# A change to a kernel

A Trainium2 kernel in raw Bass. Each change is traced through the code before it is run; then its result is given, and at the end why.

## The inputs

From the reference program:

~~~python
D_MODEL = 1024
BATCH = 1
SEQ = 1024
DEPTH = 1
DEC_BATCH = 8
DEC_SEQ = 8
PAST_LEN = 256
PAGE_SIZE = 128
BRANCH_W = D_MODEL // 2
GLA_H = 4
GLA_DK = BRANCH_W // (2 * GLA_H)
GLA_DV = BRANCH_W // GLA_H
GLA_LR = 16
GLA_TAU = 16.0
GLA_CHUNK = 64
FOX_HD = 64
FOX_H = BRANCH_W // FOX_HD
FOX_QBLK = 128
CONV_D = BRANCH_W
CONV_W = 3
N_BRANCH = 3
N_EXPERTS = 16
N_GROUPS = 4
EXP_PER_GROUP = N_EXPERTS // N_GROUPS
TOP_K = 2
D_EXPERT = D_MODEL // 4
LN_EPS = 1e-5
DEEPNORM_ALPHA = (2 * DEPTH) ** 0.25
DEEPNORM_BETA = (8 * DEPTH) ** -0.25
IN_SPLITS = (
    ('gla_q', GLA_H * GLA_DK), ('gla_k', GLA_H * GLA_DK), ('gla_v', GLA_H * GLA_DV),
    ('gla_a', GLA_LR), ('gla_r', GLA_H * GLA_DV),
    ('fox_q', FOX_H * FOX_HD), ('fox_k', FOX_H * FOX_HD), ('fox_v', FOX_H * FOX_HD),
    ('fox_f', FOX_H),
    ('conv_b', CONV_D), ('conv_c', CONV_D), ('conv_h', CONV_D),
    ('gate', N_BRANCH * D_MODEL),
)
D_IN = sum(n for _, n in IN_SPLITS)
~~~

The reference program's inputs, by name, type and shape:

~~~text
x_prompt: float32 [1, 1024, 1024]
x_sample: float32 [8, 8, 1024]
cache_fox_k: float32 [1, 20, 128, 8, 64]
cache_fox_v: float32 [1, 20, 128, 8, 64]
cache_fox_logf: float32 [1, 20, 128, 8]
state_gla: float32 [1, 8, 4, 64, 128]
state_conv: float32 [1, 8, 2, 512]
page_table: int32 [8, 2]
w_in: float32 [1, 1024, 7704]
w_gla_a2: float32 [1, 16, 256]
b_gla_a: float32 [1, 256]
gla_norm_g: float32 [1, 512]
b_fox_f: float32 [1, 8]
conv_w: float32 [1, 3, 512]
w_branch: float32 [1, 3, 512, 1024]
w_out: float32 [1, 1024, 1024]
ln1_g: float32 [1, 1024]
ln1_b: float32 [1, 1024]
w_router: float32 [1024, 16]
b_router: float32 [16]
w_e_gate: float32 [1, 16, 1024, 256]
w_e_up: float32 [1, 16, 1024, 256]
w_e_down: float32 [1, 16, 256, 1024]
ln2_g: float32 [1, 1024]
ln2_b: float32 [1, 1024]
~~~

## The kernel

This version passes the check below. Parts that the changes do not touch are left out, as marked.

~~~python
from contextlib import ExitStack
import concourse.bass as bass
import numpy as np
from concourse import mybir
F32 = mybir.dt.float32
F32R = mybir.dt.float32r
I32 = mybir.dt.int32
U32 = mybir.dt.uint32
BF16 = mybir.dt.bfloat16
ALU = mybir.AluOpType
ACT = mybir.ActivationFunctionType
X = mybir.AxisListType.X
D = 1024
KC = D // 128
SEQ = 1024
DB, DT = 8, 8
TOK = SEQ + DB * DT
BW = 512
H_GLA, DK, DV = 4, 64, 128
LR = 16
H_FOX, HD = 8, 64
CHUNK = 64
PAGE = 128
NPAGE = 2
# ... lines 25 to 33 left out
BIG = 1.0e30
class Chain:
    def __init__(self, eng, sem, start=0):
        self.eng, self.sem, self.n = eng, sem, start
# ... lines 38 to 44 left out
    last = [n for n in nums if n + 1 not in nums]
# ... lines 46 to 56 left out
SLAB = 3 * KC * 128
# ... lines 58 to 69 left out
def stage_front(nc, sh):
# ... lines 71 to 112 left out
    with ExitStack() as ctx:
        def sb(name, shape, dt=F32):
            return ctx.enter_context(nc.sbuf_tensor("fr_" + name, shape, dt))
        def sem(name):
            return sh.sem("fr_" + name)
# ... lines 118 to 120 left out
        S = sh.slab_raw[:, RW * W1:RW * W1 + 4 * 2 * DV].rearrange("p (b n) -> p b n", b=4)
# ... lines 122 to 127 left out
        T = sb("T", [128, 3, TOK])
        sg = T[:, 0, 0:768].rearrange("p (b n) -> p b n", b=2)
        rows = T[0:19, 1, 0:BW]
        late = T[:, 1:3, :].rearrange("p a n -> p (a n)")
# ... lines 132 to 134 left out
        z, logf, a = kend[0:H_FOX, :], y[0:H_FOX, :], u[0:H_FOX, 0:TOK]
# ... lines 136 to 138 left out
        qz = sb("qz", [128, 9 * 64])
# ... lines 140 to 164 left out
        POOL_DONE = 8 + 3 + 3 + 5
        sh.front = Shared()
        sh.front.x_in = x_in
        sh.front.units, sh.front.chunks, sh.front.bank2 = (unit_mm, len(units)), (ol_ready, len(chunk)), (b2_free, len(bank2))
        sh.front.unit_free = [(unit_free[i], len(range(i, len(units), 2))) for i in range(2)]
        sh.front.o_st = [(o_st[r], 32 * (len(chunk) // RO)) for r in range(RO)]
        sh.front.gla_st, sh.front.c_st, sh.front.s0_new, sh.front.o_out = (gla_st, 16 * 8), (c_st, 32), (s0_new, 8), (o_out, 2 * NT)
# ... lines 172 to 332 left out
            def transpose_rows():
                eng.wait_ge(c_in, 96)
                eng.wait_ge(x_tail, 2 * NT)
                for c in range(4):
                    mm = eng.transpose(sh.ps[:, 2, 32 * c:32 * c + 19], rows[:, 128 * c:128 * c + 128], sh.ident[0:19, 0:19])
                mm.then_inc(b2_mm, 1)
# ... lines 339 to 814 left out
            def normalise(p):
                eng.wait_ge(o_out, NT * (p + 1))
                eng.tensor_scalar(ss[:, :], ss[:, :], 1.0 / DV, EPS, ALU.mult, ALU.add).then_inc(ss_ready, 1)
                eng.wait_ge(root_ready, p + 1)
                ch(eng.reciprocal(rstd[:, :], ss[:, :]))
                ov = v[:, p].rearrange("p t (h n) -> p (t h) n", h=2)
                eng.tensor_tensor(ov[:, 0:16], ov[:, 0:16], rstd[:, 0:16].unsqueeze(2).broadcast_to([128, 16, DV]), ALU.mult)
                eng.tensor_tensor(ov[0:64, 16:18], ov[0:64, 16:18], rstd[0:64, 16:18].unsqueeze(2).broadcast_to([64, 2, DV]),
                                  ALU.mult).then_inc(on_ready, 1)
# ... lines 824 to 906 left out
def stage_fox(nc, sh):
# ... lines 908 to 911 left out
    with ExitStack() as ctx:
        def sb(name, shape, dt=F32):
            return ctx.enter_context(nc.sbuf_tensor("fx_" + name, shape, dt))
        def sem(name):
            return sh.sem("fx_" + name)
# ... lines 917 to 925 left out
        P, PT = sb("P", [128, 3, SEQ]), sb("PT", [128, 2, 8, 128])
# ... lines 927 to 940 left out
        sh.fox = Shared()
        sh.fox.pv_done, sh.fox.oT_lo, sh.fox.v_st, sh.fox.k_st = (
            (pv_done, 2 * NQ), (oT_lo, NQ), (v_st, 32), (k_st, 32 * 4))
        sh.fox.o_st = [(o_st[i], 32 * (NQ // 2)) for i in range(2)]
# ... lines 945 to 959 left out
        def last(table, Q, h=None):
# ... lines 961 to 965 left out
        def s_bank(Q, h, c):
            return 1 + 2 * (s_no[Q, c] % 2) + h
# ... lines 968 to 1024 left out
        def _(eng):
# ... lines 1026 to 1075 left out
            def transpose_keys(p, g):
                C = k_chunk[p, g]
                eng.wait_ge(unit_free, kq_unit(p, 0, g) + 1)
                if C >= 2:
                    eng.wait_ge(pt_out, C - 1)
                for i in range(3):
                    m = 128 if 3 * g + i < 8 else 64
                    mm = eng.transpose(sh.ps[0:m, 5 + C % 2, 128 * i:128 * i + 128],
                                       kT[:, g % 2, 128 * i:128 * i + m], sh.ident[:, :])
                mm.then_inc(p_tr, 1)
            def scores(Q):
                p, qt = divmod(Q, 8)
                eng.wait_ge(tails, 6 * p + 3 + (qt // 3 if Q else 2) + 1)
                at = slice(128 * qt, 128 * qt + 128)
# ... lines 1090 to 1105 left out
            def transpose_probs(Q, h):
                I = 2 * Q + h
                eng.wait_ge(p_ready, I + 1)
                for c in range(n_chunk(Q)):
                    C = chunk_no[Q, h, c]
                    if C >= 2:
                        eng.wait_ge(pt_out, C - 1)
                    for t in range(4 * c, min(4 * c + 4, Q % 8 + 1)):
                        mm = eng.transpose(sh.ps[:, 5 + C % 2, 128 * (t % 4):128 * (t % 4) + 128],
                                           P[:, I % 3, 128 * t:128 * t + 128], sh.ident[:, :])
                    mm.then_inc(p_tr, 1)
            def weigh_values(Q):
                p, qt = divmod(Q, 8)
                if Q >= 1:
                    eng.wait_ge(oT_lo, Q)
                eng.wait_ge(pt_out, last(chunk_no, Q, 1) + 1)
                for t in range(qt + 1):
                    for h in range(2):
                        mm = eng.matmul(oT[64 * h:64 * h + 64, :], v[:, t, 64 * (2 * p + h):64 * (2 * p + h) + 64],
                                        PT[:, h, t, :], start=(t == 0), stop=(t == qt), skip_group_check=True)
                        if t == qt:
                            mm.then_inc(pv_done, 1)
# ... lines 1128 to 1150 left out
        def _(eng):
# ... lines 1152 to 1172 left out
            def place_keys(p, g):
                n = kq_unit(p, 0, g)
                t0, tn = GROUPS[g]
                pn = min(tn, SEQ - t0)
                raw = copy_out(p, 0, g)
                if p >= 2:
                    eng.wait_ge(s_mm, last(s_no, 8 * (p - 2) + 7) + 1)
                eng.wait_ge(unit_free, n + 1)
                eng.activation(kh[:, p % 2, t0:t0 + pn], raw[:, 0:pn], ACT.Copy).then_inc(k_head, 1)
                if g == 2:
                    eng.activation(sh.kTs[:, p, :], raw[:, pn:tn], ACT.Copy)
# ... lines 1184 to 1221 left out
            def exponent(Q, h):
                I, kn = 2 * Q + h, 128 * (Q % 8 + 1)
                eng.wait_ge(s_out, last(out_no, Q, h) + 1)
                eng.activation(P[:, I % 3, 0:kn], P[:, I % 3, 0:kn], ACT.Exp, scale=-1.0,
                               bias=low[:, I % 4, n_chunk(Q) - 1:n_chunk(Q)],
                               accum_out=rsum[:, Q % 4, h:h + 1]).then_inc(exp_done, 1)
            def place_probs(Q, h):
                if Q >= 1:
                    eng.wait_ge(pv_done, 2 * (Q - 1) + h + 1)
                for c in range(n_chunk(Q)):
                    C = chunk_no[Q, h, c]
                    eng.wait_ge(p_tr, C + 1)
                    nt = min(4, Q % 8 + 1 - 4 * c)
                    eng.activation(PT[:, h, 4 * c:4 * c + nt, :].rearrange("p t n -> p (t n)"),
                                   sh.ps[:, 5 + C % 2, 0:128 * nt], ACT.Copy).then_inc(pt_out, 1)
# ... lines 1237 to 1291 left out
        def _(eng):
# ... lines 1293 to 1328 left out
            def normalise(Q, h):
                I, kn = 2 * Q + h, 128 * (Q % 8 + 1)
                eng.wait_ge(exp_done, I + 1)
                ch(eng.reciprocal(rinv[:, I % 4:I % 4 + 1], rsum[:, Q % 4, h:h + 1]))
                eng.tensor_scalar(P[:, I % 3, 0:kn], P[:, I % 3, 0:kn], rinv[:, I % 4:I % 4 + 1], None,
                                  ALU.mult).then_inc(p_ready, 1)
# ... lines 1335 to 1388 left out
def head_gates(sh, eng, n):
    raw, hi, _lo = weight_views(sh, 2, 12)
    ks = gate_part(n)
    eng.wait_ge(sh.g_loaded, 32 * (n + 1) if n < 8 else 256 + 64 * (n - 7))
    eng.activation(hi[:, n % 2, :, ks], raw[:, :, ks], ACT.Copy, scale=gate_scale(n)).then_inc(sh.g_head, 1)
# ... lines 1394 to 1397 left out
    eng.scalar_tensor_tensor(out=lo[:, n % 2, :, ks], in0=raw[:, :, ks], scalar=gate_scale(n), in1=f32(hi[:, n % 2, :, ks]),
                             op0=ALU.mult, op1=ALU.subtract).then_inc(sh.g_split, 1)
# ... lines 1400 to 1415 left out
def m_count(t, part=1):
    return t + 1 + 3 * part
def out_m_heads(sh, eng, t, ks=slice(0, KC)):
    at = slice(128 * t, min(128 * t + 128, TOK))
    eng.activation(sh.xh[:, ks, at], sh.m[:, ks, at], ACT.Copy).then_inc(sh.m_head, 1)
def out_m_tails(sh, eng, t, ks=slice(0, KC), part=1):
    at = slice(128 * t, min(128 * t + 128, TOK))
    eng.wait_ge(sh.m_head, m_count(t, part))
    eng.tensor_tensor(sh.xl[:, ks, at], sh.m[:, ks, at], f32(sh.xh[:, ks, at]), ALU.subtract).then_inc(sh.m_tail, 1)
def stage_gates(nc, sh):
    UJ = 24
    NP = DB * NPAGE
    R = 2 * DB * DT
    PAST = NPAGE * PAGE
# ... lines 1430 to 1435 stand in the diff
        def sem(name):
# ... lines 1437 to 1463 stand in the diff
        sh.gates = Shared()
# ... lines 1465 to 1482 stand in the diff
        def _(eng):
            ch = Chain(eng, pool_s)
            ch(eng.memset(after[:, :], 1.0))
# ... lines 1486 to 1506 stand in the diff
                if i == 10:
                    eng.wait_ge(k_tr, 11)
                n = page(eng, i)
# ... lines 1510 to 1516 stand in the diff
                if i >= RK:
                    eng.wait_ge(k_tr, i - RK + 1)
                n = page(eng, i)
                eng.dma_start(kp(i), sh.cache_fox_k[0, bass.ds(n, 1)].rearrange("o s h d -> (o s) (h d)")
# ... lines 1521 to 1527 stand in the diff
                    eng.dma_start(f32(dst[:, :, :]), src[j].rearrange("(k p) n -> p k n", p=128)).then_inc(o_in, 16)
            eng.wait_ge(*sh.fox.v_st)
            eng.wait_ge(*sh.fox.pv_done)
            for i in range(NP):
                n = load_page(i)
# ... lines 1533 to 1539 stand in the diff
            eng.wait_ge(pv_mm, 4)
            load_branch(0)
            eng.wait_ge(oT_lo, 2)
            for dst, src in ((sh.oT_hi, soh), (sh.oT_lo, sol)):
                eng.dma_start(dst[1, :, SEQ:TOK].rearrange("(c p) n -> p c n", p=128), f32(src[:, :, :])).then_inc(stored, 16)
            for n in range(5, 9):
                load_gates(sh, eng, n)
            eng.wait_ge(stored, 32)
# ... lines 1548 to 1551 left out
                for s in range(2, 5 if j == 1 else 4):
                    load_gates(sh, eng, 4 * j + 4 + s)
# ... lines 1554 to 1561 stand in the diff
                u, part = divmod(n, 4)
                if part == 0:
# ... lines 1564 to 1569 left out
                    if u == 7:
                        eng.wait_ge(*sh.fox.oT_lo)
                    if u >= 8:
                        eng.wait_ge(sg_ready, u - 1)
                mm = gate_quarter(sh, eng, sh.ps[:, gate_bank(0, u), :], u, part)
                if part == 3:
                    mm.then_inc(gate_mm, 1)
            def gate_pieces(a, b):
                for n in range(a, b):
                    gate_piece(n)
            def transpose_keys(i):
                eng.wait_ge(k_in[i % RK], 16 * (i // RK + 1))
                if i >= 2:
                    eng.wait_ge(k_out, i - 1)
                for p in range(4):
# ... lines 1585 to 1652 stand in the diff
                    v = 3 * (2 * s + c) + g
                    if j > 0 or v >= 4:
# ... lines 1655 to 1666 left out
            def branch(j, s, c):
                if s == 0 and c == 0:
# ... lines 1669 to 1707 stand in the diff
                    branch(0, s, c)
            eng.wait_ge(oT_lo, 2)
# ... lines 1710 to 1718 left out
        def _(eng):
            def first_gate(u):
# ... lines 1721 to 1775 stand in the diff
                for p in range(4):
                    mm = eng.activation(soh[r, p, :].rearrange("p (b t) -> p b t", b=DB), o[r, p, :, h, :], ACT.Copy)
                mm.then_inc(oT_hi, 1)
            first_gate(20)
            first_gate(21)
            head_gates(sh, eng, 4)
            first_gate(22)
            first_gate(23)
            eng.wait_ge(stored, 32)
            head_gates(sh, eng, 5)
# ... lines 1786 to 1788 left out
            for j in (1, 2):
                for s in range(4):
# ... lines 1791 to 1798 left out
                    elif s == 2:
                        eng.wait_ge(br_mm, UJ * j + 6 * s + 6)
                        eng.wait_ge(sh.pre_in, 16)
                        eng.activation(sh.slab_hi[:, 0:SLAB], sh.slab_raw[:, :], ACT.Copy).then_inc(sh.pre_head, 1)
# ... lines 1803 to 1808 left out
        @block.vector
        def _(eng):
# ... lines 1811 to 1829 stand in the diff
                ch(eng.reciprocal(rinv[:, p:p + 1], rsum[:, p:p + 1]))
                eng.tensor_scalar(P[:, p % 2, :], P[:, p % 2, :], rinv[:, p:p + 1], None, ALU.mult).then_inc(p_ready, 1)
            def place_new(p):
# ... lines 1833 to 1839 stand in the diff
                eng.wait_ge(br_mm, v + 1)
                eng.scalar_tensor_tensor(out=sh.m[:, fb, t0:t0 + tn], in0=sh.m[:, fb, t0:t0 + tn], scalar=1.0,
                                         in1=sh.ps[:, branch_bank(v), 0:tn], op0=ALU.add, op1=ALU.mult).then_inc(m_done, 1)
            def accumulate(j, v):
                fb, (t0, tn) = v // 3, GROUPS[v % 3]
# ... lines 1845 to 1849 left out
                eng.tensor_tensor(sh.m[:, fb, t0:t0 + tn], sh.m[:, fb, t0:t0 + tn], sg[:, v % 4, 0:tn],
                                  ALU.add).then_inc(m_done, 1)
            ch(eng.memset(qbd[:, :, :, :, :], 0.0))
            for h in range(2):
# ... lines 1854 to 1887 stand in the diff
                r = slice(64 * h, 64 * h + 64)
                for p in range(4):
                    last = eng.tensor_tensor(sol[r, p, :].rearrange("p (b t) -> p b t", b=DB), o[r, p, :, h, :],
                                             f32(soh[r, p, :]).rearrange("p (b t) -> p b t", b=DB), ALU.subtract)
                last.then_inc(oT_lo, 1)
# ... lines 1893 to 1931 left out
    ch(eng.reduce_max(best, value, axis=X))
    if n == 1:
        ch(eng.scalar_tensor_tensor(out=out, in0=value, scalar=best, in1=desc, op0=ALU.is_equal, op1=ALU.mult))
# ... lines 1935 to 1939 left out
def pick_two(sh, eng, ch, c, ts):
# ... lines 1941 to 1944 left out
    at = 0
# ... lines 1946 to 1954 left out
    ch(eng.scalar_tensor_tensor(out=pm, in0=sh.oh1[:, ts, :], scalar=-4.0, in1=pm, op0=ALU.mult, op1=ALU.add))
    first_max(sh, eng, ch, c, ts, pm, sh.v2[:, ts], sh.oh2[:, ts, :], NE)
def stage_out(nc, sh):
    TB = 3
    with ExitStack() as ctx:
        def sb(name, shape, dt=F32):
            return ctx.enter_context(nc.sbuf_tensor("wo_" + name, shape, dt))
        def sem(name):
            return sh.sem("wo_" + name)
        w_raw = sb("w_raw", [128, KC - TB, D])
        KS = 2 * SLAB // D
        part = [t[:, :].rearrange("p (k n) -> p k n", k=KS) for t in (sh.slab_hi, sh.slab_lo)]
# ... lines 1967 to 1984 left out
        sh.early.desc = sb("desc", [128, NE])
        stored = [sh.dma_sem(f"wo_stored{i}") for i in range(TB)]
        sh.rows_stored = [(stored[i], stores_done(NT // TB, i)) for i in range(TB)]
# ... lines 1988 to 2098 left out
        def _(eng):
# ... lines 2100 to 2111 left out
            def exponent(i, ts):
                eng.wait_ge(exp_in, i + 1)
                eng.activation(sh.early.e[:, ts, :], sh.early.e[:, ts, :], ACT.Exp).then_inc(exp_out, 1)
# ... lines 2115 to 2146 left out
        def _(eng):
# ... lines 2148 to 2192 left out
            def normalise(t):
# ... lines 2194 to 2238 left out
NTILE = (2 * TOK - NE) // 128 + NE
WC = 2048
RGU, RDN, RX, RY = 3, 2, 4, 2
def routing(nc, sh, ctx, mo):
    def sb(name, shape, dt=F32):
        return ctx.enter_context(nc.sbuf_tensor("rt_" + name, shape, dt))
    def sem(name):
        return ctx.enter_context(nc.semaphore("rt_" + name))
# ... lines 2247 to 2250 left out
    last = slice(NT - 1, NT)
# ... lines 2252 to 2259 left out
    base = sb("base", [128, NE, NT])
    before_, ones = sb("before", [128, 128]), sb("ones", [128, 128])
# ... lines 2262 to 2268 left out
    late = mo.y[:, :, :].rearrange("p a n -> p (a n)")
    in_blk = late[:, 0:N2 * NTILE].rearrange("p (s n) -> p s n", s=N2)
    found, own = sb("found", [128, NTILE], I32), sb("own", [128, 1])
    (pool_s, dve_s, act_s, exp_in, oh_ready, r_mm, slots_ready, slots_mm) = (sem(n) for n in (
        "pool", "dve", "act", "exp_in", "oh_ready", "r_mm", "slots_ready", "slots_mm"))
    quarters = [slice(0, 5), slice(5, NT), slice(NT, NT + 5), slice(NT + 5, 2 * NT)]
    POOL_DONE = 14
# ... lines 2276 to 2298 left out
        def exponent(eng):
            eng.wait_ge(exp_in, 1)
            eng.activation(c8.e[:, last, :], c8.e[:, last, :], ACT.Exp).then_inc(act_s, 1)
# ... lines 2302 to 2384 left out
def stage_experts(nc, sh):
    with ExitStack() as ctx:
        def sb(name, shape, dt=F32):
            return ctx.enter_context(nc.sbuf_tensor("mo_" + name, shape, dt))
        def sem(name):
            return ctx.enter_context(nc.semaphore("mo_" + name))
# ... lines 2391 to 2402 left out
        mo.eid, mo.after = sb("eid", [128, 1], I32), sb("after", [1, NE], I32)
# ... lines 2404 to 2688 left out
        def _(eng):
# ... lines 2690 to 2757 left out
            def normalise(t):
                c = slice(t, t + 1)
                eng.wait_ge(mean_ready, t + 1)
                eng.wait_ge(t_in[t], 16)
                ch(eng.scalar_tensor_tensor(out=y[:, t % 2, :], in0=total(t), scalar=negmean[:, c], in1=gb,
                                            op0=ALU.add, op1=ALU.mult))
                eng.wait_ge(std_ready, t + 1)
                ch(eng.reciprocal(rstd[:, c], std[:, c]))
                eng.scalar_tensor_tensor(out=total(t), in0=y[:, t % 2, :], scalar=rstd[:, c], in1=bb,
                                         op0=ALU.mult, op1=ALU.add).then_inc(o_ready, 1)
# ... lines 2768 to 2773 left out
def build(nc, ins, outs, upto=99):
    sh = Shared()
    sh.x_prompt = ins["x_prompt"]
    sh.x_sample = ins["x_sample"]
    sh.cache_fox_k = ins["cache_fox_k"]
    sh.cache_fox_v = ins["cache_fox_v"]
    sh.cache_fox_logf = ins["cache_fox_logf"]
    sh.state_gla = ins["state_gla"]
    sh.state_conv = ins["state_conv"]
    sh.page_table = ins["page_table"]
    sh.w_in = ins["w_in"]
    sh.w_gla_a2 = ins["w_gla_a2"]
    sh.b_gla_a = ins["b_gla_a"]
    sh.gla_norm_g = ins["gla_norm_g"]
    sh.b_fox_f = ins["b_fox_f"]
    sh.conv_w = ins["conv_w"]
    sh.w_branch = ins["w_branch"]
    sh.w_out = ins["w_out"]
    sh.ln1_g = ins["ln1_g"]
    sh.ln1_b = ins["ln1_b"]
    sh.w_router = ins["w_router"]
    sh.b_router = ins["b_router"]
    sh.w_e_gate = ins["w_e_gate"]
    sh.w_e_up = ins["w_e_up"]
    sh.w_e_down = ins["w_e_down"]
    sh.ln2_g = ins["ln2_g"]
    sh.ln2_b = ins["ln2_b"]
    sh.y_prompt = outs["y_prompt"]
    sh.y_sample = outs["y_sample"]
    sh.prompt_fox_k = outs["prompt_fox_k"]
    sh.prompt_fox_v = outs["prompt_fox_v"]
    sh.prompt_fox_logf = outs["prompt_fox_logf"]
    sh.prompt_gla = outs["prompt_gla"]
    sh.prompt_conv = outs["prompt_conv"]
    sh.sample_fox_k = outs["sample_fox_k"]
    sh.sample_fox_v = outs["sample_fox_v"]
    sh.sample_fox_logf = outs["sample_fox_logf"]
    sh.sample_gla = outs["sample_gla"]
    sh.sample_conv = outs["sample_conv"]
    sh.oT_hi = nc.dram_tensor("oT_hi", [3, BW, TOK], F32, kind="Internal").ap()
    sh.oT_lo = nc.dram_tensor("oT_lo", [3, BW, TOK], F32, kind="Internal").ap()
    sh.x1_dram = nc.dram_tensor("x1_dram", [128 + TOK, D], F32, kind="Internal").ap()
    sh.acc_dram = nc.dram_tensor("acc_dram", [128 + TOK, D], F32, kind="Internal").ap()
    sh.c_dram = nc.dram_tensor("c_dram", [4, H_FOX, TOK], F32, kind="Internal").ap()
    with ExitStack() as ctx:
        def sb(name, shape, dt=F32):
            return ctx.enter_context(nc.sbuf_tensor(name, shape, dt))
        sems, used = ctx.enter_context(ExitStack()), []
        def sem(name):
            used.append(sems.enter_context(nc.semaphore(name)))
            return used[-1]
        sh.sem = sem
        sh.dma_sem = lambda name: ctx.enter_context(nc.semaphore(name))
        sh.ps = ctx.enter_context(nc.psum_tensor("ps", [128, 8, 512], F32))
        sh.ident = sb("ident", [128, 128])
        sh.fox_w_in = [sem("fox_w_in0"), sem("fox_w_in1")]
        sh.fox_head, sh.fox_tail = sem("fox_head"), sem("fox_tail")
        sh.gate_mm, sh.sg_ready = sem("gate_mm"), sem("sg_ready")
        sh.half_head, sh.half_tail = sem("half_head"), sem("half_tail")
        sh.g_loaded, sh.g_head, sh.g_split = sem("g_loaded"), sem("g_head"), sem("g_split")
        sh.pre_in, sh.pre_head, sh.pre_tail = sem("pre_in"), sem("pre_head"), sem("pre_tail")
        sh.m_head, sh.m_tail = sem("m_head"), sem("m_tail")
        sh.lg = sb("lg", [128, NT, NE])
        sh.oh1, sh.oh2 = sh.ps[:, 0, 0:NT * NE].rearrange("p (t e) -> p t e", e=NE), sh.lg
        sh.v1, sh.v2 = (sh.ps[:, 0, NT * (NE + i):NT * (NE + i) + NT] for i in range(2))
# ... lines 2839 to 2844 stand in the diff
            stage_front(nc, sh)
            sh.heads = dense.enter_context(nc.sbuf_tensor("heads", [128, D], F32))
            sh.qs, sh.kTs = (sh.heads[:, 256 * i:256 * i + 256].rearrange("p (c n) -> p c n", c=4) for i in range(2))
            sh.vs = sh.heads[0:DB * DT, 512:1024]
            sh.pages = dense.enter_context(nc.sbuf_tensor("pages", [1, DB * NPAGE], I32))
            with ExitStack() as over:
                sh.early = choice_space(nc, over, "ch_")
            with ExitStack() as over:
                sh.m = over.enter_context(nc.sbuf_tensor("m", [128, KC, TOK], F32))
# ... lines 2854 to 2856 left out
            dense.enter_context(nc.sbuf_tensor("m_space", [128, KC, TOK], F32))
# ... lines 2858 to 2883 left out
    for name, shape in _OUTS:
# ... lines 2885 to 2888 left out
~~~

## The check

Each version is built for the chip and then run in the instruction-level simulator with its race detector on. The run must end, and the outputs must be finite and agree with the reference within bounds. A version can fail by a data race, a semaphore race, a deadlock, NaN or inf, wrong values, a read of memory that it has not written, or a refusal by the build. The simulator fills memory that was never written with NaN and refuses most reads of bytes that still belong to an earlier tile.

## Change 1, to the kernel above

~~~diff
--- before.py
+++ after.py
@@ -1430,6 +1430,7 @@
     KN = PAST + DB * DT
     RK = 4
     FIRST = 30
+    SEL = DB * H_FOX + DT + H_FOX
     with ExitStack() as ctx:
         def sb(name, shape, dt=F32):
             return ctx.enter_context(nc.sbuf_tensor("gt_" + name, shape, dt))
@@ -1437,27 +1438,29 @@
             return sh.sem("gt_" + name)
         w_raw, w_hi, w_lo = weight_views(sh, 2, 12)
         with ExitStack() as pages:
-            lf, cneg, v_pages = (pages.enter_context(nc.sbuf_tensor("gt_" + n, shape, F32)) for n, shape in (
-                ("lf", [128, DB, NPAGE, H_FOX]), ("cneg", [H_FOX, DB * DT]), ("vp", [128, NP, BW])))
+            lf, v_pages = (pages.enter_context(nc.sbuf_tensor("gt_" + n, shape, F32)) for n, shape in (
+                ("lf", [128, NPAGE, DB, H_FOX]), ("vp", [128, NP, BW])))
         oh, ol = sb("oh", [128, 4, TOK], F32R), sb("ol", [128, 4, TOK], F32R)
         sg = sb("sg", [128, 4, 384])
         mx, nm, rsum, rinv = (sb(n, [128, 4]) for n in ("mx", "nm", "rsum", "rinv"))
         flat = sg[:, :, :].rearrange("p a n -> p (a n)")
-        KT = flat[:, 0:1024].rearrange("p (b c n) -> p b c n", b=2, c=4)
-        PT = flat[:, 1024:1536].rearrange("p (b g n) -> p b g n", b=2, g=NPAGE)
+        PT = flat[:, 0:1024].rearrange("p (b g j c s n) -> p b g j c s n", b=2, g=NPAGE, j=2, c=4, s=2)
+        rows = flat[:, 1024:1280].rearrange("p (b n) -> p b n", b=2)
+        PTn = flat[0:DB * DT, 1280:1536].rearrange("p (b n) -> p b n", b=2)
         spare = [w_raw[:, c, 8:12, :].rearrange("p k n -> p (k n)") for c in range(2)]
         qbd = spare[0].rearrange("p (c b h t) -> p c b h t", c=4, b=DB, h=2)
-        selh = spare[1][0:H_FOX, :].rearrange("p (c n) -> p c n", c=4)
+        sel = spare[1][0:SEL, :].rearrange("p (c n) -> p c n", c=4)
         soh, sol = (w[:, 1, 0, 8:10, :].rearrange("p k n -> p (k n)").rearrange("p (c n) -> p c n", c=4) for w in (w_hi, w_lo))
         late = [sh.m[:, fb, :] for fb in range(8)]
-        after, ones, at = late[5][:, 0:128], late[5][:, 128:256], late[5][:, 256:384].rearrange("p (i h) -> p i h", h=H_FOX)
-        tsel, bsel = late[5][0:DT, 384:512], late[5][0:DB, 512:640]
-        tmask, bmask = late[5][0:DT, 640:704], late[5][0:DB, 704:768]
+        after, ones = late[5][:, 0:128], late[5][:, 128:256]
+        bias = late[5][0:SEL, 768:768 + KN]
         P = late[6][:, 0:2 * KN].rearrange("p (b n) -> p b n", b=2)
-        ST = late[7][:, 0:512].rearrange("p (b i h t) -> p b i h t", b=2, i=NP, h=2)
-        PTn = late[7][0:DB * DT, 512:768].rearrange("p (b n) -> p b n", b=2)
+        qz = late[7][:, 0:1024].rearrange("p (c j b s n) -> p c j b s n", c=4, j=2, b=4, s=2)
+        def KT(i):
+            at = SLAB + 2 * SLAB * (i % DB // 4) + 12 * 128 * (i % 4) + 8 * 128
+            return sh.slabs[:, at:at + 512].rearrange("p (c n) -> p c n", c=4)
         def kp(i):
-            return late[7 - i % RK // 2][:, BW * (i % 2):BW * (i % 2) + BW]
+            return late[(4, 6)[i % RK // 2]][:, BW * (i % 2):BW * (i % 2) + BW]
         def vp(i):
             return v_pages[:, i, :]
         split = sh.g_split
@@ -1465,18 +1468,24 @@
         gate_mm, sg_ready = sh.gate_mm, sh.sg_ready
         (o_in, br_mm, mul_done, m_done) = (sem(n) for n in ("o_in", "br_mm", "mul_done", "m_done"))
         sh.gates.br_mm, sh.gates.m_done = (br_mm, 3 * UJ), (m_done, 3 * UJ)
-        (pool_s, dve_s, lf_in, k_tr, k_out, a_mm, st_mm, st_out, s_mm, nm_ready, exp_done, p_ready,
-         p_tr, pt_out, pn_out, pv_mm, oT_hi, oT_lo, stored, q_ready) = (sem(n) for n in (
-             "pool", "dve", "lf_in", "k_tr", "k_out", "a_mm", "st_mm", "st_out", "s_mm",
-             "nm_ready", "exp_done", "p_ready", "p_tr", "pt_out", "pn_out", "pv_mm", "oT_hi", "oT_lo", "stored", "q_ready"))
+        (pool_s, dve_s, lf_in, k_tr, k_out, past_mm, s_mm, nm_ready, exp_done, p_ready,
+         p_tr, pt_out, pn_out, pv_mm, row_out, row_tr, oT_hi, oT_lo, stored, score_in) = (sem(n) for n in (
+             "pool", "dve", "lf_in", "k_tr", "k_out", "past_mm", "s_mm", "nm_ready", "exp_done",
+             "p_ready", "p_tr", "pt_out", "pn_out", "pv_mm", "row_out", "row_tr", "oT_hi", "oT_lo", "stored", "score_in"))
         k_in = [sem(f"k_in{i}") for i in range(RK)]
         v_in = sh.dma_sem("gt_v_in")
         block = sh.block
         last_page = sh.cache_fox_k.shape[1] - 1
         def page(eng, i):
-            return eng.value_load(sh.pages[0:1, i:i + 1], min_val=0, max_val=last_page)
+            g, b = divmod(i, DB)
+            at = b * NPAGE + g
+            return eng.value_load(sh.pages[0:1, at:at + 1], min_val=0, max_val=last_page)
         def gate_bank(j, v):
             return (4, 7)[v % 2] if j == 0 else v % 4
+        def s_bank(p):
+            return (5, 6, 2, 3)[p]
+        def probs(j):
+            return sh.ps[:, 0, 0:256].rearrange("p (g c j n) -> p g c j n", g=NPAGE, c=4, j=2)[:, :, :, j, :]
         def branch_bank(v):
             return (5, 6, 4, 7)[v % 4]
         @block.gpsimd
@@ -1486,21 +1495,27 @@
             ch(eng.affine_select(out=after[:, :], in_=after[:, :], compare_op=ALU.is_gt, fill=0.0, base=0,
                                  pattern=[[-1, 128]], channel_multiplier=1))
             ch(eng.memset(ones[:, :], 1.0))
-            for m, fill, pattern in ((tsel, 1.0, [[0, 2 * DB], [-1, DT]]), (bsel, 1.0, [[-1, DB], [0, 2 * DT]]),
-                                     (bmask, 0.0, [[-1, DB], [0, DT]])):
-                ch(eng.memset(m[:, :], 0.0 if fill else -BIG))
-                view = m[:, :].rearrange("p (a b) -> p a b", a=pattern[0][1])
-                ch(eng.affine_select(out=view, in_=view, compare_op=ALU.not_equal, fill=fill, base=0, pattern=pattern,
+            ch(eng.memset(bias[:, :], 0.0))
+            keys, own = bias[0:DB * H_FOX + DT, PAST:KN], bias[0:DB * H_FOX, PAST:KN]
+            view = keys.rearrange("p (b t) -> p b t", b=DB)
+            ch(eng.affine_select(out=view, in_=view, compare_op=ALU.is_ge, fill=-BIG, base=-DB * H_FOX,
+                                 pattern=[[0, DB], [-1, DT]], channel_multiplier=1))
+            ch(eng.memset(own, 0.0))
+            view = own.rearrange("p (b t) -> p b t", b=DB)
+            ch(eng.affine_select(out=view, in_=view, compare_op=ALU.is_ge, fill=-BIG, base=0,
+                                 pattern=[[-H_FOX, DB], [0, DT]], channel_multiplier=1))
+            ch(eng.affine_select(out=view, in_=view, compare_op=ALU.is_ge, fill=-BIG, base=H_FOX - 1,
+                                 pattern=[[H_FOX, DB], [0, DT]], channel_multiplier=-1))
+            ch(eng.memset(sel[:, :, :], 0.0))
+            for p in range(4):
+                view = sel[:, p, :].rearrange("p (b h t) -> p b h t", b=DB, h=2)
+                ch(eng.affine_select(out=view, in_=view, compare_op=ALU.not_equal, fill=1.0, base=-2 * p,
+                                     pattern=[[-H_FOX, DB], [-1, 2], [0, DT]], channel_multiplier=1))
+                ch(eng.affine_select(out=view, in_=view, compare_op=ALU.not_equal, fill=1.0, base=-DB * H_FOX,
+                                     pattern=[[0, DB], [0, 2], [-1, DT]], channel_multiplier=1))
+                ch(eng.affine_select(out=view, in_=view, compare_op=ALU.not_equal, fill=1.0,
+                                     base=-DB * H_FOX - DT - 2 * p, pattern=[[0, DB], [-1, 2], [0, DT]],
                                      channel_multiplier=1))
-            ch(eng.memset(tmask[:, :], 0.0))
-            view = tmask[:, :].rearrange("p (b t) -> p b t", b=DB)
-            ch(eng.affine_select(out=view, in_=view, compare_op=ALU.is_ge, fill=-BIG, base=0, pattern=[[0, DB], [-1, DT]],
-                                 channel_multiplier=1))
-            ch(eng.memset(selh[:, :, :], 0.0))
-            for p in range(4):
-                view = selh[:, p, :].rearrange("p (b h t) -> p b h t", b=DB, h=2)
-                ch(eng.affine_select(out=view, in_=view, compare_op=ALU.not_equal, fill=1.0, base=-2 * p,
-                                     pattern=[[0, DB], [-1, 2], [0, DT]], channel_multiplier=1))
             for i in range(NP):
                 if i == 4:
                     eng.wait_ge(k_tr, 6)
@@ -1510,7 +1525,7 @@
                 eng.dma_start(vp(i), sh.cache_fox_v[0, bass.ds(n, 1)].rearrange("o s h d -> (o s) (h d)")
                               ).then_inc(v_in, 16)
             eng.wait_ge(v_in, 16 * NP)
-        POOL_DONE = 3 + 6 + 2 + 5
+        POOL_DONE = 3 + 5 + 13
         @block.sync
         def _(eng):
             def load_page(i):
@@ -1521,7 +1536,7 @@
                               ).then_inc(k_in[i % RK], 16)
                 return n
             def load_logf(i, n):
-                eng.dma_start(lf[:, i // NPAGE, i % NPAGE, :],
+                eng.dma_start(lf[:, i // DB, i % DB, :],
                               sh.cache_fox_logf[0, bass.ds(n, 1)].rearrange("o s h -> (o s) h")).then_inc(lf_in, 16)
             def load_branch(j):
                 for dst, src in ((oh, sh.oT_hi), (ol, sh.oT_lo)):
@@ -1533,7 +1548,8 @@
                 load_logf(i, n)
                 if i == 5:
                     load_gates(sh, eng, 2)
-            eng.dma_start(cneg[:, :], sh.c_dram[1, :, SEQ:TOK]).then_inc(lf_in, 16)
+            eng.wait_ge(pool_s, 8)
+            eng.dma_start(bias[DB * H_FOX + DT:SEL, PAST:KN], sh.c_dram[1, :, SEQ:TOK]).then_inc(lf_in, 16)
             load_gates(sh, eng, 3)
             eng.wait_ge(s_mm, 4)
             load_gates(sh, eng, 4)
@@ -1554,8 +1570,6 @@
             eng.wait_ge(split, 16)
             eng.dma_start(sh.slab_raw[:, :].rearrange("p (k n) -> p k n", k=3),
                           sh.w_out[0, 0:384, :].rearrange("(k p) n -> p k n", p=128)).then_inc(sh.pre_in, 16)
-        def st_bank(p):
-            return sh.ps[:, 2 + p // 2, 256 * (p % 2):256 * (p % 2) + 256]
         @block.tensor
         def _(eng):
             def gate_piece(n):
@@ -1585,68 +1599,62 @@
                     mm = eng.transpose(sh.ps[:, i % 2, 128 * p:128 * p + 128], kp(i)[:, 128 * p:128 * p + 128],
                                        sh.ident[:, :])
                 mm.then_inc(k_tr, 1)
-            def past_scores(i):
-                b, g = divmod(i, NPAGE)
-                if i == 0:
-                    eng.wait_ge(q_ready, 2)
-                eng.wait_ge(k_out, i + 1)
+            def past_scores(g):
+                if g == 0:
+                    eng.wait_ge(score_in, 3)
+                eng.wait_ge(k_out, DB * (g + 1))
                 for p in range(4):
-                    at0 = 128 * g + 16 * b
-                    mm = eng.matmul(st_bank(p)[:, at0:at0 + 16], KT[:, i % 2, p, :],
-                                    qbd[:, p, b].rearrange("p h t -> p (h t)"), start=True, stop=True, skip_group_check=True)
-                mm.then_inc(st_mm, 1)
+                    for j in range(2):
+                        for c in range(4):
+                            mm = eng.matmul(sh.ps[32 * c:32 * c + 32, s_bank(p), 128 * g:128 * g + 128],
+                                            qz[:, p, j, c].rearrange("p s n -> p (s n)"), KT(2 * c + j)[:, p, :],
+                                            start=(g == 0 and j == 0), stop=False, skip_group_check=True)
+                mm.then_inc(past_mm, 1)
             def decay():
                 eng.wait_ge(lf_in, 16 * NP + 16)
-                rows = [lf[:, :, g, :] for g in range(NPAGE)]
-                eng.matmul(sh.ps[:, 6, 0:64], after[:, :], rows[0], start=True, stop=False, skip_group_check=True)
-                eng.matmul(sh.ps[:, 6, 0:64], ones[:, :], rows[1], start=False, stop=True, skip_group_check=True)
-                eng.matmul(sh.ps[:, 6, 64:128], after[:, :], rows[1], start=True, stop=True,
-                           skip_group_check=True).then_inc(a_mm, 1)
+                eng.wait_ge(k_out, NP)
+                logf = [lf[:, g].rearrange("p b h -> p (b h)") for g in range(NPAGE)]
+                out = sh.ps[0:DB * H_FOX, 1, 0:PAST]
+                eng.matmul(out[:, 0:128], logf[0], after[:, :], start=True, stop=False, skip_group_check=True)
+                eng.matmul(out[:, 0:128], logf[1], ones[:, :], start=False, stop=True, skip_group_check=True)
+                eng.matmul(out[:, 128:256], logf[1], after[:, :], start=True, stop=True,
+                           skip_group_check=True).then_inc(past_mm, 1)
             def row_scores(p):
-                out = sh.ps[:, 5 + p % 2, :]
-                if p >= 2:
-                    eng.wait_ge(exp_done, p - 1)
-                new = out[:, PAST:KN]
-                eng.matmul(new, qbd[:, p].rearrange("p b h t -> p (b h t)"), sh.kTs[:, p, :], start=True, stop=False,
-                           skip_group_check=True)
-                eng.matmul(new, selh[:, p, :], cneg[:, :], start=False, stop=False, skip_group_check=True)
-                eng.matmul(new, tsel[:, :], tmask[:, :], start=False, stop=False, skip_group_check=True)
-                eng.matmul(new, bsel[:, :], bmask[:, :], start=False, stop=True, skip_group_check=True)
-                eng.wait_ge(st_out, p + 1)
-                for g in range(NPAGE):
-                    mm = eng.transpose(out[:, 128 * g:128 * g + 128],
-                                       ST[:, p % 2, DB * g:DB * g + DB].rearrange("p b h t -> p (b h t)"), sh.ident[:, :])
-                mm.then_inc(s_mm, 1)
+                out = sh.ps[:, s_bank(p), 0:KN]
+                if p == 0:
+                    eng.wait_ge(score_in, 4)
+                eng.matmul(out[:, PAST:KN], qbd[:, p].rearrange("p b h t -> p (b h t)"), sh.kTs[:, p, :], start=False,
+                           stop=False, skip_group_check=True)
+                eng.matmul(out, sel[:, p, :], bias[:, :], start=False, stop=True, skip_group_check=True).then_inc(s_mm, 1)
             def transpose_probs(p):
                 eng.wait_ge(p_ready, p + 1)
                 if p >= 1:
                     eng.wait_ge(pt_out, p)
-                    eng.wait_ge(pn_out, p)
+                    eng.wait_ge(pn_out, 2 * p)
                 bank = sh.ps[:, 0, :]
                 eng.transpose(bank[0:64, 256:384], P[:, p % 2, PAST:KN], sh.ident[:, :])
                 for g in range(NPAGE):
                     mm = eng.transpose(bank[:, 128 * g:128 * g + 128], P[:, p % 2, 128 * g:128 * g + 128], sh.ident[:, :])
                 mm.then_inc(p_tr, 1)
-            def weigh_values(p, part):
+            def weigh_values(p):
                 cc = slice(128 * p, 128 * p + 128)
-                out = sh.ps[:, 1, cc]
-                if part == 0:
-                    if p == 0:
-                        eng.wait_ge(v_in, 16 * NP)
-                    eng.wait_ge(pn_out, p + 1)
-                    eng.wait_ge(pt_out, p + 1)
-                    eng.matmul(out, sh.vs[:, cc], PTn[:, p % 2, :], start=(p == 0), stop=False, skip_group_check=True)
-                for i in range(4 * part, 4 * part + 4):
-                    b, g = divmod(i, NPAGE)
-                    mm = eng.matmul(out[:, 16 * b:16 * b + 16], vp(i)[:, cc], PT[:, p % 2, g, 16 * b:16 * b + 16],
-                                    start=False, stop=(i == NP - 1), skip_group_check=True)
-                if part == 3:
-                    mm.then_inc(pv_mm, 1)
-            def weigh_between(p, n):
-                for part in range(4):
-                    weigh_values(p, part)
-                    if part < 3:
-                        gate_piece(n + part)
+                if p == 0:
+                    eng.wait_ge(v_in, 16 * NP)
+                eng.wait_ge(pn_out, 2 * p + 2)
+                eng.wait_ge(pt_out, p + 1)
+                eng.matmul(sh.ps[:, s_bank(p), 0:128], PTn[:, p % 2, :], sh.vs[:, cc], start=True, stop=False,
+                           skip_group_check=True)
+                for g in range(NPAGE):
+                    for j in range(2):
+                        for c in range(4):
+                            mm = eng.matmul(sh.ps[32 * c:32 * c + 32, s_bank(p), 0:128],
+                                            PT[:, p % 2, g, j, c].rearrange("p s n -> p (s n)"),
+                                            vp(DB * g + 2 * c + j)[:, cc], start=False,
+                                            stop=(g == NPAGE - 1 and j == 1), skip_group_check=True)
+                mm.then_inc(pv_mm, 1)
+            def transpose_rows(p):
+                eng.wait_ge(row_out, p + 1)
+                eng.transpose(sh.ps[:, 1, 128 * p:128 * p + 128], rows[:, p % 2, :], sh.ident[:, :]).then_inc(row_tr, 1)
             def units(j, s, c, kind, bank, ks, hi, lo, done, groups):
                 for g in groups:
                     t0, tn = GROUPS[g]
@@ -1669,39 +1677,46 @@
                     eng.wait_ge(o_in, 32 * j + 32)
                 units(j, s, c, "branch", branch_bank, range(4), oh, ol, br_mm, range(3))
             gate_pieces(24, FIRST)
-            for i in range(NP + 1):
-                if i < NP:
-                    transpose_keys(i)
-                if i >= 1:
-                    past_scores(i - 1)
-                gate_piece(FIRST + i)
+            n = FIRST
+            for i in range(NP):
+                transpose_keys(i)
+                gate_piece(n)
+                n += 1
+                if i % DB == DB - 1:
+                    past_scores(i // DB)
+                if i % 4 == 3:
+                    gate_piece(n)
+                    n += 1
             eng.wait_ge(pool_s, POOL_DONE)
             decay()
-            gate_pieces(47, 49)
+            gate_pieces(50, 52)
             row_scores(0)
-            gate_pieces(49, 51)
             row_scores(1)
-            gate_pieces(51, 53)
+            gate_piece(52)
+            row_scores(2)
+            row_scores(3)
+            gate_piece(53)
             transpose_probs(0)
-            gate_pieces(53, 55)
-            row_scores(2)
-            gate_pieces(55, 57)
-            weigh_between(0, 57)
+            gate_piece(54)
+            weigh_values(0)
+            gate_piece(55)
+            transpose_probs(1)
+            gate_piece(56)
+            weigh_values(1)
+            transpose_rows(0)
+            gate_piece(57)
+            transpose_probs(2)
+            gate_piece(58)
+            weigh_values(2)
+            transpose_rows(1)
+            gate_piece(59)
+            transpose_probs(3)
             gate_piece(60)
-            transpose_probs(1)
+            weigh_values(3)
+            transpose_rows(2)
             gate_pieces(61, 63)
-            row_scores(3)
-            gate_pieces(63, 65)
-            weigh_between(1, 65)
-            gate_piece(68)
-            transpose_probs(2)
-            gate_pieces(69, 71)
-            weigh_between(2, 71)
-            gate_piece(74)
-            transpose_probs(3)
-            gate_pieces(75, 77)
-            weigh_between(3, 77)
-            gate_pieces(80, 96)
+            transpose_rows(3)
+            gate_pieces(63, 96)
             for s in range(4):
                 eng.wait_ge(split, 4 + s + 1)
                 for c in range(2):
@@ -1721,55 +1736,63 @@
                 fb, (t0, tn) = u // 3, GROUPS[u % 3]
                 if u == 6:
                     eng.wait_ge(*sh.fox.v_st)
-                if fb == 5 and u % 3 == 0:
+                if fb == 4 and u % 3 == 0:
                     eng.wait_ge(k_tr, NP)
                 eng.wait_ge(gate_mm, u + 1)
                 eng.activation(sh.m[:, fb, t0:t0 + tn], sh.ps[:, gate_bank(0, u), 0:tn], ACT.Tanh,
                                scale=0.5).then_inc(sg_ready, 1)
             def place_keys(i):
                 eng.wait_ge(k_tr, i + 1)
+                if i >= DB:
+                    eng.wait_ge(past_mm, 1)
                 if i >= 2:
-                    eng.wait_ge(st_mm, i - 1)
                     eng.wait_ge(k_out, i)
-                eng.activation(KT[:, 0].rearrange("p c n -> p (c n)"), sh.ps[:, 0, :], ACT.Copy).then_inc(k_out, 1)
+                eng.activation(KT(i).rearrange("p c n -> p (c n)"), sh.ps[:, 0, :], ACT.Copy).then_inc(k_out, 1)
             def exponent(p):
                 eng.wait_ge(nm_ready, p + 1)
                 if p >= 2:
                     eng.wait_ge(p_tr, p - 1)
-                eng.activation(P[:, p % 2, :], sh.ps[:, 5 + p % 2, 0:KN], ACT.Exp, bias=nm[:, p:p + 1],
+                eng.activation(P[:, p % 2, :], sh.ps[:, s_bank(p), 0:KN], ACT.Exp, bias=nm[:, p:p + 1],
                                accum_out=rsum[:, p:p + 1]).then_inc(exp_done, 1)
             def place_probs(p):
                 eng.wait_ge(p_tr, p + 1)
                 if p >= 2:
                     eng.wait_ge(pv_mm, p - 1)
-                eng.activation(PT[:, p % 2].rearrange("p g n -> p (g n)"), sh.ps[:, 0, 0:256], ACT.Copy).then_inc(pt_out, 1)
+                eng.activation(PT[:, p % 2, :, 0, :, 0, :], probs(0), ACT.Copy).then_inc(pt_out, 1)
             head_half(sh, eng, 1)
             first_gate(6)
-            for i in range(0, NP, 2):
-                place_keys(i)
-                if i % 4 == 0:
-                    first_gate(7 + i // 4)
-                if i == 8:
-                    head_gates(sh, eng, 2)
+            place_keys(0)
+            first_gate(7)
+            place_keys(2)
+            place_keys(4)
+            first_gate(8)
+            place_keys(6)
+            first_gate(9)
+            place_keys(8)
+            head_gates(sh, eng, 2)
+            place_keys(10)
+            first_gate(10)
+            place_keys(12)
+            place_keys(14)
             first_gate(11)
+            first_gate(12)
             exponent(0)
-            first_gate(12)
             exponent(1)
             place_probs(0)
-            head_gates(sh, eng, 3)
+            exponent(2)
             first_gate(13)
-            exponent(2)
-            first_gate(14)
             place_probs(1)
             exponent(3)
+            place_probs(2)
+            first_gate(14)
+            place_probs(3)
+            head_gates(sh, eng, 3)
             first_gate(15)
             first_gate(16)
-            place_probs(2)
             first_gate(17)
-            place_probs(3)
             first_gate(18)
             first_gate(19)
-            eng.wait_ge(pv_mm, 4)
+            eng.wait_ge(row_tr, 4)
             o = sh.ps[:, 1, :].rearrange("p (c b h t) -> p c b h t", c=4, b=DB, h=2)
             for h in range(2):
                 r = slice(64 * h, 64 * h + 64)
@@ -1811,19 +1834,13 @@
             ch = Chain(eng, dve_s)
             def place_keys(i):
                 eng.wait_ge(k_tr, i + 1)
-                if i >= 2:
-                    eng.wait_ge(st_mm, i - 1)
+                if i >= DB:
+                    eng.wait_ge(past_mm, 1)
                 eng.wait_ge(k_out, i)
-                eng.tensor_copy(KT[:, 1].rearrange("p c n -> p (c n)"), sh.ps[:, 1, :]).then_inc(k_out, 1)
-            def add_decay(p):
-                if p >= 2:
-                    eng.wait_ge(s_mm, p - 1)
-                eng.tensor_tensor(ST[:, p % 2], st_bank(p).rearrange("p (i h t) -> p i h t", h=2, t=DT),
-                                  at[:, :, 2 * p:2 * p + 2].unsqueeze(3).broadcast_to([128, NP, 2, DT]),
-                                  ALU.add).then_inc(st_out, 1)
+                eng.tensor_copy(KT(i).rearrange("p c n -> p (c n)"), sh.ps[:, 1, :]).then_inc(k_out, 1)
             def maximum(p):
                 eng.wait_ge(s_mm, p + 1)
-                ch(eng.reduce_max(mx[:, p:p + 1], sh.ps[:, 5 + p % 2, 0:KN], axis=X))
+                ch(eng.reduce_max(mx[:, p:p + 1], sh.ps[:, s_bank(p), 0:KN], axis=X))
                 eng.tensor_scalar(nm[:, p:p + 1], mx[:, p:p + 1], -1.0, None, ALU.mult).then_inc(nm_ready, 1)
             def normalise(p):
                 eng.wait_ge(exp_done, p + 1)
@@ -1833,7 +1850,13 @@
                 eng.wait_ge(pt_out, p + 1)
                 if p >= 2:
                     eng.wait_ge(pv_mm, p - 1)
+                eng.tensor_copy(PT[:, p % 2, :, 1, :, 1, :], probs(1)).then_inc(pn_out, 1)
                 eng.tensor_copy(PTn[:, p % 2, :], sh.ps[0:64, 0, 256:384]).then_inc(pn_out, 1)
+            def place_rows(p):
+                eng.wait_ge(pv_mm, p + 1)
+                if p >= 2:
+                    eng.wait_ge(row_tr, p - 1)
+                eng.tensor_copy(rows[:, p % 2, :], sh.ps[:, s_bank(p), 0:128]).then_inc(row_out, 1)
             def multiply(v):
                 fb, (t0, tn) = v // 3, GROUPS[v % 3]
                 eng.wait_ge(sg_ready, v + 1)
@@ -1854,34 +1877,41 @@
                 r = slice(64 * h, 64 * h + 64)
                 for p in range(4):
                     last = eng.tensor_copy(qbd[r, p, :, h, :], sh.qs[r, p, :].rearrange("p (b t) -> p b t", b=DB))
-                last.then_inc(q_ready, 1)
+                last.then_inc(score_in, 1)
+            ch(eng.memset(qz[:, :, :, :, :, :], 0.0))
+            eng.wait_ge(score_in, 2)
+            for j in range(2):
+                last = eng.tensor_copy(qz[:, :, j, :, j, :],
+                                       qbd[:, :, :, :, :].rearrange("p c (b j) h t -> p c b j (h t)", j=2)[:, :, :, j, :])
+            last.then_inc(score_in, 1)
             tail_half(sh, eng, 1)
             eng.wait_ge(sh.half_tail, 2)
             eng.sem_inc(split, 1)
             for i in range(1, NP, 2):
                 place_keys(i)
+                if i == 1:
+                    ch(eng.memset(PT[:, :, :, :, :, :, :], 0.0))
                 if i == 9:
                     tail_gates(sh, eng, 2)
-            eng.wait_ge(a_mm, 1)
-            ch(eng.tensor_copy(at[:, :, :].rearrange("p i h -> p (i h)"), sh.ps[:, 6, 0:128]))
-            eng.wait_ge(st_mm, NP)
-            add_decay(0)
-            add_decay(1)
+            eng.wait_ge(past_mm, 3)
+            eng.tensor_copy(bias[0:DB * H_FOX, 0:PAST], sh.ps[0:DB * H_FOX, 1, 0:PAST]).then_inc(score_in, 1)
             maximum(0)
-            add_decay(2)
+            maximum(1)
             normalise(0)
-            maximum(1)
-            add_decay(3)
+            maximum(2)
             normalise(1)
+            maximum(3)
             place_new(0)
-            maximum(2)
             normalise(2)
+            normalise(3)
+            place_new(1)
+            place_rows(0)
+            place_new(2)
+            place_rows(1)
+            place_new(3)
+            place_rows(2)
+            place_rows(3)
             tail_gates(sh, eng, 3)
-            place_new(1)
-            maximum(3)
-            normalise(3)
-            place_new(2)
-            place_new(3)
             o = sh.ps[:, 1, :].rearrange("p (c b h t) -> p c b h t", c=4, b=DB, h=2)
             eng.wait_ge(oT_hi, 2)
             for h in range(2):
@@ -2839,6 +2869,8 @@
         with ExitStack() as dense, nc.Block() as sh.block:
             sh.xh = dense.enter_context(nc.sbuf_tensor("xh", [128, KC, TOK], F32R))
             sh.xl = dense.enter_context(nc.sbuf_tensor("xl", [128, KC, TOK], F32R))
+            with ExitStack() as over:
+                sh.slabs = over.enter_context(nc.sbuf_tensor("slabs", [128, 5 * SLAB], F32))
             sh.slab_raw = dense.enter_context(nc.sbuf_tensor("slab_raw", [128, SLAB], F32))
             sh.slab_hi = dense.enter_context(nc.sbuf_tensor("slab_hi", [128, 2 * SLAB], F32R))
             sh.slab_lo = dense.enter_context(nc.sbuf_tensor("slab_lo", [128, 2 * SLAB], F32R))
~~~

### Trace

1. Hunks in order.
- Setup adds `SEL` = 64+8+8 = 80, drops `cneg`, and reorders `lf` to [128,2,8,8].
- Views: `PT` becomes flat 0:1024, `rows` 1024:1280, `PTn` 1280:1536. `sel` and `bias` get 80 partitions. `qz` sits in `late[7]`, `KT(i)` in `sh.slabs`, and `kp` in `late[4]` and `late[6]`.
- Semaphores `st_mm, st_out, a_mm, q_ready` go; `past_mm, row_out, row_tr, score_in` come. `s_bank` = 5,6,2,3.
- Pool builds new masks, and `POOL_DONE` = 21.
- Sync changes the `lf` index and moves the c row into `bias` after `pool_s` 8.
- PE gets new scores, decay, values, row transposes and schedule.
- ACT and DVE follow. `sh.slabs` overlays the three slabs.

2. Pool count. `after` memset, its select and `ones` make 3. `bias` memset, select, memset, select, select make 5. `sel` makes 1+4*3 = 13. The sum is 21, and the sync wait of 8 falls exactly after the last `bias` write. The c row then lands on partitions 72:80, which Pool wrote before count 8. Closed.

3. Mask values. `keys` keeps p-64-t >= 0, so row 64+t' keeps keys t <= t', which is causal; rows 0:64 are reset by `memset(own, 0.0)`. `own` then keeps 8b <= p <= 8b+7. For `sel`, column (b,h,t) of pair p has ones at 8b+2p+h (at most 63), at 64+t and at 72+2p+h. Each query therefore adds its decay row, its causal row and its c row. The most negative sum is -2e30, which is finite. All 80 by 320 elements are set by the first memset, so no NaN enters. `late[5]` columns 768:1088 end exactly at TOK.

4. Do pages and batches agree? `page` uses b*2+g with (g,b) = divmod(i,8); `lf[:, i//8, i%8]`, `KT(2c+j)` and `vp(8g+2c+j)` use the same i. i=9 gives g=1, b=1, table entry 3. Agreement holds.

5. `KT` addresses: i=0 gives 3072+1024 = 4096, in `slab_hi`; i=3 gives 8704..9216, the end of `slab_hi`. i=4 gives 10240; i=7 ends at 15360 = 5*SLAB. Each is columns 8:12 of one (slot, c) block, matching the `soh` view `w_hi[:,1,0,8:10]`. `sh.slabs` is released before the three are allocated, and 12288-byte pieces follow on without padding, so the bytes coincide. Gates 2 and 3 write hi/lo elsewhere only if `gate_part` gives 0:8; that line is left out, but `qbd` already occupies `w_raw` columns 8:12 while they load. `load_gates(4)` waits `s_mm` 4, after the last read of `qbd` and `sel`. `soh` overlays `KT(2)` only after `row_tr` 4.

6. Is `KT` reuse guarded? i>=8 waits `past_mm` 1, which past_scores(0) raises after `k_out` 8. PE calls it at i=7, after transpose 7. ACT reaches place_keys(6) and DVE place_keys(7) without needing `past_mm`. Values of `k_out` stay serial, since each place waits for count i. No cycle, no ambiguity.

7. PSUM bits. In bank s_bank(p), g=0, j=0 has `start=True` with M=32 at partition 32c: the Trainium skill's PSUM page says this clears the whole bank for that quadrant only. j=1 adds; the unused half of `qz` is zero, so the other batch gains nothing. g=1 finds clear bits at 128:256 and overwrites, then adds. row_scores writes 256:320 with clear bits, then the bias matmul adds over 0:320. Correct without a further start.

8. Decay: `lf` as stationary gives [64,128] in bank 1, after `k_out` 16 released it. The third matmul's start clears bits and leaves columns 0:128 in place. DVE copies 0:64 by 256 after `past_mm` 3 and raises `score_in` to 4; row_scores(0) waits 4. `score_in` counts 2 from the halves, 1 from `qz`, 1 here, all DVE.

9. Values. weigh_values starts over s_bank(p), whose readers finished before `p_ready` p+1. PT strides: 2*2*2*4*2*16 = 1024. ACT writes j=0,s=0; DVE writes j=1,s=1; the rest is zero from the memset after place_keys(1), ordered through later `k_out` counts. `pn_out` rises twice per p, and the waits are 2p and 2p+2. Result is [(b h t), d]; the row transpose puts [d,(b h t)] in bank 1, the layout `o` expects. Bank 0 is never read by ACT and DVE together, because place_new waits `pt_out` p+1.

10. Deadlock walk. The loop issues pieces 30..49, then 50..95 without gap. Piece 32 (u=8) needs `sg_ready` 7, given by first_gate(6). Piece 40 needs 9 from first_gate(8), whose piece 35 came at i=4. Piece 48 needs 11 from first_gate(10), ready at piece 43. Tail: weigh(0) needs place_new(0), which DVE reaches after maximum(3); exponent(3) is not needed there. first_gate(13) waits piece 55, after weigh(0). normalise(3) needs exponent(3), behind place_probs(1), behind transpose_probs(1); that needs only `p_ready` 2. transpose_rows(1) needs place_rows(1), after place_new(2) and place_probs(2), fed by transpose_probs(2). first_gate(14) needs piece 59, which comes after these. place_probs(3) then feeds weigh(3). It runs out.

11. Early overwrites by gates: fb 4 waits `k_tr` 16; fb 5 comes after exponent(3), so `bias` is read; fb 6 after place_probs(3), so `P` is transposed; fb 7 after `qz`. The moved wait suffices. `load_branch(0)` over the pages waits `pv_mm` 4.

12. Newly early write: DVE's `memset(qz...)` in `late[7]` waits neither `sh.fox.v_st` nor `pv_done`, while sync's page loads wait both. Could attention data still live there? Old `kp` wrote `late[7]` 0:1024 after those two. `sh.fox.oT_lo`, if DVE's last attention work, follows the matmuls; the layout of the attention buffers is left out. ACT's `v_st` wait at u == 6 suggests the value buffer begins near fb 2; 16 KiB from there ends short of `late[7]`. Not settled, only likely.

13. Operand forms: the copies have three free dimensions. The memsets of `PT` (six free dimensions) and `qz` (five) are contiguous; `qbd`'s has four. Whether the builder folds them is not visible. Column starts 0, 32, 64, 96 with M=32 are allowed by the tensor engine page of the Trainium skill.

14. Weighing: values, counts, banks and schedule close. What stays open is the early `qz` write (a race) and the many-dimensional memsets (a refusal), neither shown by a printed line. The riskiest new access otherwise is `KT` reuse, closed by `eng.wait_ge(past_mm, 1)`. The forecast is a pass.

Verdict before the run: it passes the check (chance of passing: 66 in 100).

### Result

The version passed the check. It also gave the right result on a Trainium2 chip.

## Why change 1 passed

A near version failed with a data race:

~~~text
PsumBankConflict: PSUM bank conflict (core 0): Activation READ(ps) and the earlier DVE READ(ps) both use PSUM bank 0, partitions 0-31, and nothing orders them: the earlier instruction is DVE instruction #782 and engine Activation is only synchronized with DVE instructions through #774.
Prior Instruction I-12083 : DVE TensorCopy out=[dt.float32@gt_sg_set+1280:[[1536, 64], [1, 128]]] in=[dt.float32@ps_set+256:[[4096, 64], [1, 128]]]  update:S[gt_pn_out]++1
[cut]
~~~

From that version to this one:

~~~diff
--- before.py
+++ after.py
@@ -1609,5 +1609,5 @@
                             mm = eng.matmul(sh.ps[32 * c:32 * c + 32, s_bank(p), 128 * g:128 * g + 128],
                                             qz[:, p, j, c].rearrange("p s n -> p (s n)"), KT(2 * c + j)[:, p, :],
-                                            start=(j == 0), stop=False, skip_group_check=True)
+                                            start=(g == 0 and j == 0), stop=False, skip_group_check=True)
                 mm.then_inc(past_mm, 1)
             def decay():
@@ -1624,5 +1624,5 @@
                 if p == 0:
                     eng.wait_ge(score_in, 4)
-                eng.matmul(out[:, PAST:KN], qbd[:, p].rearrange("p b h t -> p (b h t)"), sh.kTs[:, p, :], start=True,
+                eng.matmul(out[:, PAST:KN], qbd[:, p].rearrange("p b h t -> p (b h t)"), sh.kTs[:, p, :], start=False,
                            stop=False, skip_group_check=True)
                 eng.matmul(out, sel[:, p, :], bias[:, :], start=False, stop=True, skip_group_check=True).then_inc(s_mm, 1)
@@ -1848,5 +1848,5 @@
                 eng.tensor_scalar(P[:, p % 2, :], P[:, p % 2, :], rinv[:, p:p + 1], None, ALU.mult).then_inc(p_ready, 1)
             def place_new(p):
-                eng.wait_ge(p_tr, p + 1)
+                eng.wait_ge(pt_out, p + 1)
                 if p >= 2:
                     eng.wait_ge(pv_mm, p - 1)
~~~

The tightest place is PSUM bank 0 during the probability copies. `transpose_probs(p)` fills it. ACT then reads half of columns 0:256, the view `probs(0)`, in `place_probs(p)`, and DVE reads the same bank twice in `place_new(p)`: the added `probs(1)` copy and the `PTn` copy.

In the passing version `eng.wait_ge(pt_out, p + 1)` holds DVE until ACT's copy has completed. `eng.wait_ge(pn_out, 2 * p)` keeps the next transposes, and so ACT's next read, behind both DVE copies.

The near version had `eng.wait_ge(p_tr, p + 1)` there, the very count `place_probs(p)` waits for. PE released both readers together and nothing ordered them.

The message names the DVE copy into `gt_sg_set+1280` from 64 partitions of bank 0. That is the `PTn` copy with p even (0 or 2). The ACT side is only "Activation READ(ps)"; likely `place_probs` of the same p.

The deciding rule is in the message and in the Trainium skill's PSUM page: two engines may not use one bank and quadrant at once, reads against reads included. That page measured ScalarE and VectorE reads colliding on the chip. The kernel before the change already had the `pt_out` wait, and it covered its single DVE read there.

The trace in hindsight. Step 9 decided it: bank 0 is kept from joint reads "because place_new waits `pt_out` p+1", with the `pn_out` waits 2p and 2p+2.

False:
- Step 10, "that needs only `p_ready` 2": `transpose_probs(1)` also waits `pt_out` 1 and `pn_out` 2. Both are met earlier, so the walk still ends.
- Step 5, "12288-byte pieces": that is `slab_raw`; `slab_hi` and `slab_lo` are 24576 bytes each.

Step 12's buffer placement and step 5's `gate_part` rested on left-out lines. The result settles step 12's early `qz` write (no race reported, right result on the chip) and step 13's many-dimensional memsets (the build took them).

To carry over. When a change has ScalarE and VectorE both read one PSUM bank and quadrant after the same matmul or transpose, check that one reader is ordered behind the other's completion, not merely behind the producer's, and that the next producer waits for all the reads.
